# A change to a kernel

A Trainium2 kernel in Tile. Each change is traced through the code before it is run; then its result is given, and at the end why.

## The inputs

From the reference program:

~~~python
D_MODEL = 1024
BATCH = 1
SEQ = 256
DEPTH = 2
BLOCK = 128
A_WIDTH = D_MODEL // 2
A_HEAD_DIM = 64
A_HEADS = A_WIDTH // A_HEAD_DIM
A_KV_HEADS = A_HEADS // 4
WINDOW = 128
B_WIDTH = D_MODEL - A_WIDTH
SSM_GROUP = 16
SSM_GROUPS = B_WIDTH // SSM_GROUP
SSM_STATE = 64
DT_MIN = 0.001
DT_MAX = 0.1
C_WIDTH = D_MODEL
C_HEADS = A_HEADS
C_HEAD_DIM = C_WIDTH // C_HEADS
C_KV_HEADS = C_HEADS // 4
IDX_HEADS = 8
IDX_DIM = 64
TOPK_MAX = 256
NUM_BUCKETS = 32
REL_MAX_DIST = 1024
EPS = 1e-6
NEG_INF = -1e30
EVEN_SPLITS = (A_WIDTH, A_KV_HEADS * A_HEAD_DIM, A_KV_HEADS * A_HEAD_DIM, A_WIDTH, B_WIDTH, B_WIDTH)
ODD_SPLITS = (C_WIDTH, C_KV_HEADS * C_HEAD_DIM, C_KV_HEADS * C_HEAD_DIM, C_WIDTH,
              IDX_HEADS * IDX_DIM, IDX_DIM, IDX_HEADS)
N_EVEN = (DEPTH + 1) // 2
N_ODD = DEPTH // 2
GRID_W = 64
CTX_LEN = 256
N_MIXERS = 2
N_ATTN_LAYERS = (DEPTH + 1) // 2
N_SSM_LAYERS = DEPTH // 2
HEAD_DIM = 64
N_HEADS = D_MODEL // HEAD_DIM
N_KV_HEADS = N_HEADS // 4
def setup_inputs(seed=0):
    out = dict(first_inputs(seed))
    for name, value in second_inputs(seed + 1).items():
        if name != "x":
            out[name + "_2"] = value
    return out
def setup_inputs(seed=0):
    import zlib
    import numpy as np
    out = dict(_drawn_inputs(seed))
    spreads = {}
    factors = {'norm_g': 2.772,
     'ev_q_norm_g': 8.0,
     'ev_k_norm_g': 8.0,
     'ev_sinks': 4.818,
     'ev_ssm_log_dt': 3.976,
     'ev_ssm_a_re': 200.0,
     'ev_ssm_a_im': 4.087,
     'ev_ssm_b_re': 5.222,
     'ev_ssm_b_im': 5.128,
     'ev_ssm_c_re': 5.246,
     'ev_ssm_c_im': 5.494,
     'ev_glu_b': 8.0,
     'od_q_norm_g': 8.0,
     'od_k_norm_g': 8.0,
     'ada_b_2': 3.453,
     'norm_mix_g_2': 2.819,
     'norm_ffn_g_2': 2.704,
     'attn_sinks_2': 64.0,
     'ssm_conv_b_2': 64.0,
     'ssm_D_2': 120.782,
     'ssm_norm_g_2': 23.52}
    for name, (base, spread) in spreads.items():
        noise = np.random.default_rng([zlib.crc32(name.encode()), seed]).standard_normal(out[name].shape)
        drawn = base * np.exp(spread * noise) if base else spread * noise
        out[name] = __import__('jax').numpy.asarray(drawn.astype(out[name].dtype))
    for name, factor in factors.items():
        out[name] = (out[name] * factor).astype(out[name].dtype)
    return out
~~~

## The kernel

This version passes the check below. Parts that the changes do not touch are left out, as marked.

~~~python
import math
from contextlib import ExitStack
import numpy as np
import concourse.bass as bass
import concourse.tile as tile
from concourse import mybir
F32 = mybir.dt.float32
F32R = mybir.dt.float32r
BF16 = mybir.dt.bfloat16
AF = mybir.ActivationFunctionType
ALU = mybir.AluOpType
AX = mybir.AxisListType
# ... lines 13 to 21 left out
LQ = (0, 0, 0)
# ... lines 23 to 35 left out
POF = 'cd'
# ... lines 37 to 43 left out
WX = (3, 2)
# ... lines 45 to 82 left out
def build(tc, A):
    nc = tc.nc
    T, V, S, G, SY = nc.tensor, nc.vector, nc.scalar, nc.gpsimd, nc.sync
    es = ExitStack()
    PS = bass.MemoryType.PSUM
    def D(name):
        return A[name]
    def dram(a, off, ap):
        return bass.AP(tensor=a.tensor, offset=a.offset + off, ap=ap)
    def pool(name, bufs=1, space=None, right=False):
# ... lines 93 to 107 left out
        def tile(self, shape, dtype, tag, name=None):
            return self.p.tile(shape, dtype, tag=tag, bufs=self.bufs[tag], name=name or "pm")
    psx = Banks("psx", {"d": 2, "m": 2})
# ... lines 111 to 113 left out
    def mm(out, l, r, start, stop, mark=None):
        i = T.matmul(out, l, r, start=start, stop=stop)
        if mark is not None:
            marks.setdefault(mark, i.ins)
# ... lines 118 to 120 left out
    for m in range(2):
        t = res.tile([128, 1024], F32, name=f"x{m}")
        SY.dma_start(t, D("x")[0, m * 128:(m + 1) * 128, :])
        xt.append(t)
    misc = con.tile([128, 548], F32, name="misc")
    SY.dma_start(misc, D("c_misc"))
    ident = misc[:, 0:128]
# ... lines 128 to 133 left out
    flip = misc[:, 420:548]
    class Weights:
        def __init__(self, name, raw, hl, eng, stack):
# ... lines 137 to 142 left out
            self.on_pool = 0
# ... lines 144 to 150 left out
        def load(self, parts, a, b):
# ... lines 152 to 155 left out
            with tc.high_priority(offset=WPRI):
                S.activation(h[:, :n], raw[:, :n], AF.Copy)
                (G if self.on_pool > 0 else V).tensor_tensor(l[:, :n], raw[:, :n], h[:, :n].bitcast(F32), op=ALU.subtract)
            self.on_pool -= 1
            return (h[:, :n].rearrange("p (a b) -> p a b", a=a),
                    l[:, :n].rearrange("p (a b) -> p a b", a=a))
    def cols(a, ncols, n0, k0=0, kt=8):
        return [(lambda t: t, dram(a, k0 * 128 * ncols + n0, [[ncols, 128], [128 * ncols, kt], [1, 128]]))]
    cst = ExitStack()
    wx = Weights("x", *WX, SY, es)
    wc = Weights("c", *WC, SY, cst)
# ... lines 167 to 170 left out
    SY.dma_start(gn_r, dram(D("norm_g"), 0, [[128, 16], [1, 128]]))
    for c in range(3):
        wx.ahead.append(wx.fetch(cols(D("ev_w_in"), 2304, 1280 + c * 128), 8, 128))
    ident_b = con.tile([128, 128], BF16, name="ident_b")
    V.tensor_copy(ident_b, ident)
    flip_b = con.tile([128, 128], BF16, name="flip_b")
    V.tensor_copy(flip_b, flip)
# ... lines 178 to 183 left out
    def rows(tile_, r0, name, nrow):
        a = D(name)
        SY.dma_start(tile_[r0:r0 + nrow, :], dram(a, 0, [[128, nrow], [1, 128]]))
    pp = psc.tile([128, 512], F32, tag="m", name="pp")
    T.transpose(pp[:, 0:16], gn_r, ident[:16, :16])
# ... lines 189 to 192 left out
    g_q, g_k, g_oq, g_ok = par[:, 76:77], par[:, 77:78], par[:, 78:79], par[:, 79:80]
    conv_b = par[:, 80:112]
    conv_w = par[:, 128:224]
    def w_plain(a, ncols):
        def src(k0, nk, n0, n):
            return [(lambda t: t, dram(a, k0 * 128 * ncols + n0, [[ncols, 128], [128 * ncols, nk], [1, n]]))]
        return src
    def tok_step(pt, wh, wl, ks, n, actk, kt):
        for mset in ((0,), (1,)) if ks[-1] == kt - 1 else ((0, 1),):
            for k in ks:
                ah, al = actk(k)
                for m in mset:
                    sl = slice(m * 128, (m + 1) * 128)
                    mm(pt[m][:, :n], ah[:, sl], wh[:, k - ks[0]], k == 0, False)
                    mm(pt[m][:, :n], al[:, sl], wh[:, k - ks[0]], False, False)
            for k in ks:
                ah, al = actk(k)
                for m in mset:
                    sl = slice(m * 128, (m + 1) * 128)
                    mm(pt[m][:, :n], ah[:, sl], wl[:, k - ks[0]], False, k == kt - 1)
    def dense_tok(w, src, actk, kt, chunks, evac, ps, tags="ddd"):
        for ci, (n0, n) in enumerate(chunks):
            pt = [ps.tile([128, 512], F32, tag=tags[ci], name=f"pd{ps.k}{m}") for m in range(2)]
            kstep = 1024 // n
            for k0 in range(0, kt, kstep):
                ks = range(k0, min(k0 + kstep, kt))
                wh, wl = w.load(src(k0, len(ks), n0, n), len(ks), n)
                tok_step(pt, wh, wl, ks, n, actk, kt)
            for m in range(2):
                evac(ci, m, pt[m][:, :n], n0)
    def dense_whole(w, src, actk, kt, chunks, evac, ps):
        for ci, (n0, n) in enumerate(chunks):
            pt = [ps.tile([128, 512], F32, tag="d", name=f"pd{ps.k}{m}") for m in range(2)]
            kstep = 1024 // n
            for k0 in range(0, kt, kstep):
                nk = min(kstep, kt - k0)
                raw = w.fetch(src(k0, nk, n0, n), nk, n)[:, :nk * n].rearrange("p (a b) -> p a b", a=nk)
                for k in range(k0, k0 + nk):
                    for m in range(2):
                        mm(pt[m][:, :n], actk(k)[:, m * 128:(m + 1) * 128], raw[:, k - k0], k == 0, k == kt - 1)
            for m in range(2):
                evac(ci, m, pt[m][:, :n], n0)
    def feat_tile(w, parts, actk, kt, out, mark=None):
        feat_tiles(w, parts, kt, [(actk, out)], mark)
    def feat_tiles(w, parts, kt, uses, mark=None):
        wh, wl = w.load(parts, kt, 128)
        for k in range(kt):
# ... lines 240 to 243 left out
        for k in range(kt):
            for i, (actk, out) in enumerate(uses):
                mm(out, wl[:, k], actk(k)[0], False, k == kt - 1 and i == len(uses) - 1)
# ... lines 247 to 254 left out
    def square_sum(key, m, n0, xs, junk):
        if n0 == 0:
            sums[key, m] = (wk.tile([128, 4], F32, tag=f"sq{key}{m}", name="sums"), 0)
        s, j = sums[key, m]
        S.activation(junk[:, :xs.shape[1]], xs, AF.Square, accum_out=s[:, j:j + 1])
# ... lines 260 to 271 left out
    def norm_T(src, a_col, b_col, key, ps, whole=False):
# ... lines 273 to 280 left out
        for kp in range(4):
            p = ps.tile([128, 2, 2, 128], F32, tag="m", name="pnt" + ps.k)
            for a in range(2):
                for m in range(2):
                    k = 2 * kp + a
                    T.transpose(p[:, a, m, :], xn[:, m, k * 128:(k + 1) * 128], ident)
            pv = p.rearrange("p a m t -> p a (m t)")
            if b_col is None:
                for a in range(2):
                    k = 2 * kp + a
                    S.activation(H[:, k], pv[:, a], AF.Identity, scale=a_col[:, k:k + 1])
                    V.scalar_tensor_tensor(L[:, k], pv[:, a], a_col[:, k:k + 1], H[:, k].bitcast(F32),
                                           op0=ALU.mult, op1=ALU.subtract)
            else:
                t = xn[:, :, 256 * kp:256 * kp + 256]
                for a in range(2):
                    k = 2 * kp + a
                    if kp % 2:
                        S.activation(t[:, a], pv[:, a], AF.Identity, scale=a_col[:, k:k + 1], bias=b_col[:, k:k + 1])
# ... lines 300 to 307 left out
    def split(h, l, t):
        S.activation(h, t, AF.Copy)
        V.tensor_tensor(l, t, h.bitcast(F32), op=ALU.subtract)
    A_row = con.tile([128, 64], F32, name="A_row")
    def late_params():
        rp = cx.tile([128, 512], F32, tag="ntc", name="rp")
        pa_r, pb_r, a_diag = rp[:, 0:128], rp[0:96, 128:256], rp[0:64, 256:320]
        a_log, a_pos = rp[0:64, 320:321], rp[0:64, 321:323]
        V.memset(pa_r, 0.0)
        for r0, name, n in ((16, "norm_mix_g_2", 16), (32, "norm_ffn_g_2", 16),
                            (48, "ev_glu_b", 8), (56, "ev_ssm_d", 4), (60, "ssm_norm_g_2", 16),
                            (80, "ssm_conv_b_2", 32)):
            rows(pa_r, r0, name, n)
        for r, name, n in ((76, "ev_q_norm_g", 64), (77, "ev_k_norm_g", 64), (78, "od_q_norm_g", 128),
                           (79, "od_k_norm_g", 128)):
            SY.dma_start(pa_r[r:r + 1, :], dram(D(name), 0, [[0, 1], [0, 128 // n], [1, n]]))
        rows(pb_r, 0, "ssm_conv_w_2", 96)
        pp = psx.tile([128, 512], F32, tag="m")
        T.transpose(pp[:, 0:128], pa_r, ident)
        T.transpose(pp[:, 128:224], pb_r, ident[:96, :96])
        V.tensor_copy(par[:, 16:224], pp[:, 16:224])
        for lo, hi in ((60, 76), (80, 112), (128, 224)):
            V.tensor_scalar(par[:, lo:hi], pp[:, lo:hi], 0.5, None, op0=ALU.mult)
        SY.dma_start(a_log, dram(D("ssm_A_log_2"), 0, [[1, 64], [1, 1]]))
        G.tensor_tensor(a_pos[:, 0:1], ebase[0:64, 0:1], a_log, op=ALU.pow)
        V.tensor_scalar(a_log, a_log, -e_del, 1.0, op0=ALU.mult, op1=ALU.add)
        V.scalar_tensor_tensor(a_pos[:, 1:2], a_pos[:, 0:1], -1.0, a_log, op0=ALU.mult, op1=ALU.mult)
        V.tensor_scalar(a_diag, ident[0:64, 0:64], a_pos[:, 1:2], None, op0=ALU.mult)
        pp = psx.tile([128, 512], F32, tag="m", name="pp")
        mm(pp[:, 0:64], m_le[0:64, 127:128].to_broadcast([64, 128]), a_diag, True, True)
        V.tensor_copy(A_row, pp[:, 0:64])
    def bias_tables():
        t = cx.tile([128, 2048], F32, tag="cfh", name="btab")
        oh, rb, vec = t[0:33, 0:766], t[0:33, 768:776], t[0:8, 776:1542].rearrange("p (i n) -> p i n", i=2)
        SY.dma_start(oh, D("c_oh"))
        SY.dma_start(rb[0:32], D("rel_bias"))
        V.memset(rb[32:33], 1.0)
        sc = scr.tile([2, 8, 383], F32, name="bscr")
        for i in range(2):
            pv = psx.tile([128, 512], F32, tag="m", name="pbv")
            mm(pv[0:8, 0:383], rb, oh[:, i * 383:(i + 1) * 383], True, True)
            V.tensor_copy(vec[:, i], pv[0:8, 0:383])
            SY.dma_start(sc[i], vec[:, i])
        return sc
    def load_bias(t, sc, i, h0=0):
        for dst, off, n in ((t[:, :, 0:256], 0, 256), (t[:, :, 256:384], 128, 128)):
            SY.dma_start(dst, dram(sc, (i * 8 + h0) * 383 + off, [[1, 128], [383, t.shape[1]], [1, n]]))
    def head_norm(p, psrc, nh, dh, out_view, key):
        sq = p.tile([128, 512], F32, tag="th")
        n = nh * dh
        S.activation(sq[:, :n], psrc, AF.Square)
        ss = p.tile([128, 8], F32, tag="hss" + key, bufs=2)
        V.tensor_reduce(ss[:, :nh], sq[:, :n].rearrange("p (h d) -> p h d", h=nh), axis=AX.X, op=ALU.add)
        r = rstd(ss[:, :nh], dh, nh, "h" + key)
        V.tensor_tensor(out_view, psrc.rearrange("p (h d) -> p h d", h=nh),
                        r[:, :, None].to_broadcast([128, nh, dh]), op=ALU.mult)
    def gate_feat(p, dst, srcs, actk):
        for c2 in range(len(srcs) // 2):
            pg = psx.tile([128, 2, 256], F32, tag="d", name="pg")
            for c in range(2):
                feat_tile(wx, srcs[2 * c2 + c], actk, 8, pg[:, c])
            th = p.tile([128, 2, 256], F32, tag="th")
            S.activation(th, pg, AF.Tanh, scale=0.5)
            V.scalar_tensor_tensor(dst[:, 2 * c2:2 * c2 + 2].rearrange("p a b -> p (a b)"),
                                   th.rearrange("p a b -> p (a b)"), 1.0,
                                   pg.rearrange("p a b -> p (a b)"), op0=ALU.add, op1=ALU.mult)
    def even_layer(hook):
        with ExitStack() as st:
            p = st.enter_context(pool("ev"))
            w_in = D("ev_w_in")
            NW = 2304
            actk = norm_T(xt, g_norm[:, 0:8], None, "x", psx)
            wx.on_pool = LP[0]
            uT = p.tile([128, 4, 256], F32, name="uT")
            QT = p.tile([128, 4, 256], F32, name="QT")
            KT = p.tile([128, 256], F32, name="KT")
            Vt = p.tile([128, 2, 128], F32, name="Vt")
            sgb = p.tile([128, 4, 256], F32, name="sgb")
            sga = p.tile([128, 4, 256], F32, name="sga")
            at = st.enter_context(pool("evat"))
# ... lines 388 to 400 left out
            SY.dma_start(ld, dram(D("ev_ssm_log_dt"), 0, [[2, 16], [1, 2]]))
# ... lines 402 to 404 left out
            for i, s in enumerate(("re", "im")):
                SY.dma_start(braw[:, i], dram(D("ev_ssm_b_" + s), 0, [[16, 128], [2048, 16], [1, 16]]))
                SY.dma_start(craw[:, i], dram(D("ev_ssm_c_" + s), 0, [[64, 128], [8192, 4], [1, 64]]))
# ... lines 408 to 414 left out
            T.transpose(pt[:, 0:32], pr, ident[:32, :32])
            T.transpose(pt[:, 32:48], ldx.rearrange("p a b -> p (a b)"), ident[:16, :16])
# ... lines 417 to 429 left out
            V.tensor_tensor(th_l, turn, th_h.bitcast(F32), op=ALU.subtract)
# ... lines 431 to 434 left out
            def wrap(dst):
                V.tensor_scalar(kk, dst, MAGIC, -MAGIC, op0=ALU.add, op1=ALU.add)
                V.tensor_tensor(dst, dst, kk, op=ALU.subtract)
# ... lines 438 to 444 left out
            for i in range(2):
                S.activation(tr[:, i], fr[:, i], AF.Sin, scale=(-6.283185, 6.283185)[i])
# ... lines 447 to 453 left out
            V.reciprocal(rden, rden)
# ... lines 455 to 460 left out
            V.tensor_tensor(f_im, f_im, tmp, op=ALU.subtract)
# ... lines 462 to 465 left out
            bt = p.tile([128, 16, 16], F32, tag="th", name="bt")
# ... lines 467 to 470 left out
            V.tensor_tensor(bb[:, 0], bb[:, 0], bt, op=ALU.subtract)
# ... lines 472 to 475 left out
            for i in range(2):
                for e in range(2):
                    V.tensor_scalar(bd[:, :, e], bb[:, i], par64[:, e:e + 1], None, op0=ALU.mult)
                pt = psx.tile([128, 4, 128], F32, tag="m", name="pbt")
                for j in range(4):
                    T.transpose(pt[:, j], bd[:, 4 * j:4 * j + 4].rearrange("p i e h -> p (i e h)"), ident)
                S.activation(BT[:, i], pt, AF.Copy)
                cd = bd.rearrange("p i e h -> p (i e h)").rearrange("p (j e q) -> p j e q", j=4, e=2)
                for e in range(2):
                    V.tensor_scalar(cd[:, :, e], craw[:, i], par16[:, e:e + 1], None, op0=ALU.mult)
                pt = psx.tile([128, 4, 128], F32, tag="m", name="pct")
                for j in range(4):
                    T.transpose(pt[:, j], cd[:, j].rearrange("p e q -> p (e q)"), ident)
                S.activation(CT[:, i], pt, AF.Copy)
            st0.close()
            for c2 in range(2):
                pu = psx.tile([128, 2, 256], F32, tag="d", name="pu")
# ... lines 493 to 498 stand in the diff
                         dram(w_in, 768 + a * 256 + g * 64, [[NW, 128], [128 * NW, 8], [1, 64]]))
                        for a in range(2)]
            gate_feat(p, sga, [ga_cols(g) for g in range(4)], actk)
# ... lines 502 to 507 stand in the diff
                for jj in range(2):
                    ct, sn = (tabs[:, jj, z_] for z_ in range(2))
                    x1 = xp1
                    i4 = slice(4 * q + 2 * jj, 4 * q + 2 * jj + 2)
                    def hi(z):
                        return z[:, i4, 16:32][:, :, :, None].to_broadcast([128, 2, 16, 16])
                    def lo(z):
                        return z[:, i4, 0:16][:, :, None, :].to_broadcast([128, 2, 16, 16])
                    G.tensor_tensor(ct, hi(cos_), lo(cos_), op=ALU.mult)
                    G.tensor_tensor(x1, hi(sin_), lo(sin_), op=ALU.mult)
                    G.tensor_tensor(ct, ct, x1, op=ALU.subtract)
                    G.tensor_tensor(sn, hi(sin_), lo(cos_), op=ALU.mult)
                    G.tensor_tensor(x1, hi(cos_), lo(sin_), op=ALU.mult)
                    G.tensor_tensor(sn, sn, x1, op=ALU.add)
                    for j in range(2 * jj, 2 * jj + 2):
# ... lines 523 to 532 left out
                        G.tensor_tensor(m1[:, 0], m1[:, 0], m2[:, 1], op=ALU.subtract)
# ... lines 534 to 536 left out
                            V.tensor_tensor_scan(m1[:, ri], mg, m1[:, ri], 0.0, op0=ALU.mult, op1=ALU.add)
                        V.tensor_tensor(m2, m1, sb, op=ALU.mult)
                        for ri in range(2):
                            V.scalar_tensor_tensor(m1[:, ri], m1[:, ri], (1.0, -1.0)[ri], cb[:, ri],
                                                   op0=ALU.mult, op1=ALU.mult)
                        o = py[32 * j:32 * j + 32, 0:256]
                        cs = slice(32 * j, 32 * j + 32)
                        mm(o, CT[:, 0, q, cs], m1[:, 0], True, False)
                        mm(o, CT[:, 1, q, cs], m1[:, 1], False, False)
                        mm(o, CT[:, 0, q, cs], m2[:, 1], False, False)
                        mm(o, CT[:, 1, q, cs], m2[:, 0], False, True)
                y = uT[:, q]
                y2 = xw.tile([128, 256], F32, tag="ntx", name="y2")
                V.scalar_tensor_tensor(y, y, ssm_d[:, q:q + 1], py[:, 0:256], op0=ALU.mult, op1=ALU.add)
                S.activation(y2, y, AF.Square)
                V.tensor_scalar(y2, y2, 0.044715, 1.0, op0=ALU.mult, op1=ALU.add)
# ... lines 553 to 621 stand in the diff
            glL = at.tile([128, 4, 256], F32R, tag="Tt", bufs=2, name="glL")
            for q in range(4):
                split(glH[:, q], glL[:, q], uT[:, q])
            glu_w = D("ev_glu_w")
            hb = p.tile([128, 4], F32, name="hb")
            V.tensor_scalar(hb, glu_b[:, 4:8], 0.5, None, op0=ALU.mult)
            for c in range(4):
                pg = psx.tile([128, 2, 256], F32, tag="d", name="pglu")
                wh, wl = wx.load([(lambda t, z=z: t[:, 4 * z:4 * z + 4], dram(
                    glu_w, z * 512 + c * 128, [[1024, 128], [128 * 1024, 4], [1, 128]])) for z in range(2)], 8, 128)
                for z in range(2):
                    for k in range(4):
                        mm(pg[:, z], wh[:, 4 * z + k], glH[:, k], k == 0, False, f"glu{c}")
                        mm(pg[:, z], wh[:, 4 * z + k], glL[:, k], False, False)
                        mm(pg[:, z], wl[:, 4 * z + k], glH[:, k], False, k == 3)
                tv_ = p.tile([128, 2, 256], F32, tag="th", name="tv_")
                th, v = tv_[:, 0], tv_[:, 1]
                S.activation(th, pg[:, 1], AF.Tanh, scale=0.25, bias=hb[:, c:c + 1])
                V.tensor_scalar(v, pg[:, 0], 0.5, glu_b[:, c:c + 1], op0=ALU.mult, op1=ALU.add)
                V.scalar_tensor_tensor(v, th, 1.0, v, op0=ALU.add, op1=ALU.mult)
                V.scalar_tensor_tensor(v, v, 0.25, sgb[:, c], op0=ALU.mult, op1=ALU.mult)
                split(yH[:, 4 + c], yL[:, 4 + c], v)
            ssm.close()
            w_out = D("ev_w_out")
            def wo_src(k0, nk, n0, n):
                if k0 >= 4:
                    return w_plain(w_out, 1024)(k0, nk, n0, n)
                return [((lambda t, a=a: t[a * 64:(a + 1) * 64]),
                         dram(w_out, (a * 256 + k0 * 64) * 1024 + n0, [[1024, 64], [64 * 1024, nk], [1, n]]))
                        for a in range(2)]
            dense_tok(wx, wo_src, lambda k: (yH[:, k], yL[:, k]), 8, OUTC, add_x, psx, EVTAG)
            return sc_b
    def add_x(ci, m, ps_, n0):
        xs = xt[m][:, n0:n0 + ps_.shape[1]]
        V.tensor_tensor(xs, xs, ps_, op=ALU.add)
        square_sum("x", m, n0, xs, ps_)
    def odd_layer(sc_b):
        with ExitStack() as st:
            p = st.enter_context(pool("od"))
            w_in = D("od_w_in")
            NW = 3144
            actk = norm_T(xt, g_norm[:, 8:16], None, "x", psx)
            wx.on_pool = LP[1]
            qiT = p.tile([128, 4, 256], F32, tag="Tto", bufs=2, name="qiT")
            for c2 in range(2):
                pu = psx.tile([128, 2, 256], F32, tag="d", name="pqi")
                for c in range(2):
                    feat_tile(wx, cols(w_in, NW, 2560 + (2 * c2 + c) * 128), actk, 8, pu[:, c])
                S.activation(qiT[:, 2 * c2:2 * c2 + 2], pu, AF.Copy)
# ... lines 671 to 673 left out
            feat_tile(wx, [((lambda t, e=e: t[:, :, e * 64:e * 64 + 64]), dram(
                w_in, 3072, [[NW, 128], [128 * NW, 8], [1, 64]])) for e in range(2)], actk, 8, pu[:, 0])
            feat_tile(wx, cols(w_in, NW, 3016), actk, 8, pu[:, 1])
            S.activation(kwT, pu, AF.Copy)
            wi = p.tile([128, 2, 8], F32, name="wi")
            pt = psx.tile([128, 512], F32, tag="m", name="pwi")
            for m in range(2):
                T.transpose(pt[:, m * 128:(m + 1) * 128], wiT[:, m * 128:(m + 1) * 128], ident)
# ... lines 682 to 687 left out
            for t in (1, 0):
                n = 128 * (t + 1)
                qs = slice(t * 128, t * 128 + 128)
                sc = p.tile([128, 256], F32, tag="score")
                per = 512 // n
                for h0 in range(0, 8, 2 * per):
                    pls = [psx.tile([128, per, n], F32, tag="m", name=f"pli{e}") for e in range(2)]
                    for k in range(per):
                        for e in range(2):
                            r = slice(64 * e, 64 * e + 64)
                            mm(pls[e][:, k], qiT[r, h0 // 2 + k, qs], kiT[r, 0:n], True, True)
                    rel = []
                    for e in range(2):
                        rl = p.tile([128, per, n], F32, tag="PTo", bufs=2, name="rl")
                        S.activation(rl, pls[e], AF.Relu, scale=0.125)
                        rel.append(rl)
                    for k in range(per):
# ... lines 705 to 714 left out
            QT = p.tile([128, 8, 256], F32, name="QTo")
            KT = p.tile([128, 2, 256], F32, name="KTo")
            Vt = p.tile([128, 2, 256], F32, name="Vto")
            def q_evac(ci, m, pq, n0):
                ms = slice(m * 128, (m + 1) * 128)
                qn = p.tile([128, 4, 128], F32, tag="qno")
                nh = 4 if ci < 2 else 2
                head_norm(p, pq[:, 0:nh * 128], nh, 128, qn[:, 0:nh], "o")
                pt = psx.tile([128, 4, 128], F32, tag="m", name="pqt")
                for h in range(nh):
                    T.transpose(pt[:, h], qn[:, h], flip if ci < 2 else ident)
                if ci < 2:
                    S.activation(QT[:, 4 * ci:4 * ci + 4, ms], pt, AF.Identity, scale=g_oq)
                else:
                    S.activation(KT[:, :, ms], pt[:, 0:2], AF.Identity, scale=g_ok)
                    V.tensor_copy(Vt[:, m], pq[:, 256:512])
            dense_tok(wx, w_plain(w_in, NW), actk, 8, ((0, 512), (512, 512), (1024, 512)), q_evac, psx)
            sg = p.tile([128, 8, 256], F32, name="sgo")
            gate_feat(p, sg, [cols(w_in, NW, 1536 + c * 128) for c in range(8)], actk)
            yH = act.tile([128, 8, 256], F32R, tag="hx", name="yHo")
            yL = act.tile([128, 8, 256], F32R, tag="lx", name="yLo")
            scale = float(128 ** -0.5)
            for a in range(2):
                Tz = p.tile([128, 4, 384], F32, tag="Tzo", name="Tzo")
                load_bias(Tz, sc_b, 1, 4 * a)
                for t in (1, 0):
                    n = 128 * (t + 1)
                    qs = slice(t * 128, t * 128 + 128)
                    per = 512 // n
                    Tt = p.tile([128, 4, 256], F32, tag="Tto", bufs=2)
                    for g0 in range(0, 4, per):
                        pl = psx.tile([128, per, n], F32, tag="m", name="plo")
                        for g in range(per):
                            mm(pl[:, g], QT[:, 4 * a + g0 + g, qs], KT[:, a, 0:n], True, False)
                            mm(pl[:, g], flip_b, sel[t], False, True)
                        V.scalar_tensor_tensor(Tt[:, g0:g0 + per, 0:n], pl, scale,
                                               Tz[:, g0:g0 + per, 0:256] if t else Tz[:, g0:g0 + per, 256:384],
                                               op0=ALU.mult, op1=ALU.add)
                    mx = p.tile([128, 4, 4], F32, tag="mxo", bufs=2)
                    V.reduce_max(mx[:, 0], Tt[:, :, 0:n], axis=AX.X)
                    V.tensor_scalar(mx[:, 1], mx[:, 0], -1.0, None, op0=ALU.mult)
                    for g in range(4):
                        S.activation(Tt[:, g, 0:n], Tt[:, g, 0:n], AF.Exp, bias=mx[:, 1, g:g + 1],
                                     accum_out=mx[:, 2, g:g + 1])
                    V.reciprocal(mx[:, 3], mx[:, 2])
                    for g in range(4):
                        V.tensor_scalar(Tt[:, g, 0:n], Tt[:, g, 0:n], mx[:, 3, g:g + 1], None, op0=ALU.mult)
                    po = psx.tile([128, 4, 128], F32, tag="d", name="poo")
                    for kt in range(t + 1):
                        PT = p.tile([128, 4, 128], F32, tag="PTo", bufs=2)
                        pt = psx.tile([128, 4, 128], F32, tag="m", name="ppt")
                        for g in range(4):
                            T.transpose(pt[:, g], Tt[:, g, kt * 128:(kt + 1) * 128], flip)
                        S.activation(PT, pt, AF.Copy)
                        mm(po, Vt[:, kt, a * 128:(a + 1) * 128], PT, kt == 0, kt == t)
                    o = p.tile([128, 4, 128], F32, tag="qno", name="o")
                    V.tensor_tensor(o, po, sg[:, 4 * a:4 * a + 4, qs], op=ALU.mult)
                    S.activation(yH[:, 4 * a:4 * a + 4, qs], o, AF.Copy, scale=0.5)
                    V.scalar_tensor_tensor(yL[:, 4 * a:4 * a + 4, qs], o, 0.5,
                                           yH[:, 4 * a:4 * a + 4, qs].bitcast(F32),
                                           op0=ALU.mult, op1=ALU.subtract)
            dense_tok(wx, w_plain(D("od_w_out"), 1024), lambda k: (yH[:, k], yL[:, k]), 8,
                      OUTC, add_x, psx, EVTAG)
    cT = con.tile([128, 8, 32], F32, name="cT")
    def cond_columns():
        cr2 = cx.tile([16, 256], F32, tag="adaev", name="crows")
        cr, th = cr2[:, 0:128], cr2[:, 128:256]
        rows(cr, 0, "c_2", 8)
        SY.dma_start(cr[8:16], dram(D("c_ctx_2"), 0, [[128, 8], [1, 128]]))
        S.activation(th, cr, AF.Tanh, scale=0.5)
        V.scalar_tensor_tensor(th, th, 1.0, cr, op0=ALU.add, op1=ALU.mult)
        pt = psc.tile([128, 512], F32, tag="m", name="pcc")
        T.transpose(pt[:, 0:16], th, ident[:16, :16])
# ... lines 788 to 797 left out
    def ada_put(i, pt, off):
        ev = cx.tile([128, 256], F32, tag="adaev", name="adaev")
        S.activation(ev, pt[:, 0:256], AF.Copy)
        for v in range(2):
            SY.dma_start(dram(ada_rows(i)[0], v * 6144 + off, [[256, 4], [1, 256]]), ev[v:128:32, :])
    def ada_pe(i, grp):
        pt = psc.tile([128, 512], F32, tag="s", name="pada")
        for k in range(8):
# ... lines 806 to 810 left out
            SY.dma_start(raw, dram(D("ada_w_2"), (i * 1024 + k * 128) * 6144 + grp * 1024, [[6144, 128], [1, 1024]]))
            for q in range(4):
                T.matmul(pt[32 * q:32 * q + 32, 0:256], cT[:, k, :], raw[:, q * 256:(q + 1) * 256],
                         start=k == 0, stop=k == 7, tile_position=(0, 32 * q))
        ada_put(i, pt, grp * 1024)
    def ada_finish(i, g0, g1):
        mt = mod[i]
        s1, s2 = mod_rows[i]
        n = (g1 - g0) * 8
        rb = cx.tile([96, 256], F32, tag="adaev", name="rb")
        r, b = rb[:, 0:128], rb[:, 128:256]
        for v in range(2):
            SY.dma_start(r[n * v:n * v + n], dram(s1, v * 6144 + g0 * 1024, [[128, n], [1, 128]]))
            SY.dma_start(b[n * v:n * v + n], dram(D("ada_b_2"), i * 6144 + g0 * 1024, [[128, n], [1, 128]]))
        V.tensor_tensor(r[:2 * n], r[:2 * n], b[:2 * n], op=ALU.add)
        for v in range(2):
            SY.dma_start(dram(s2, v * 6144 + g0 * 1024, [[128, n], [1, 128]]), r[n * v:n * v + n])
        pt = psc.tile([128, 512], F32, tag="m", name="padt")
        T.transpose(pt[:, 0:2 * n], r[:2 * n], ident[:2 * n, :2 * n])
        V.tensor_copy(mt[:, :, g0:g1].rearrange("p v w k -> p v (w k)"),
                      pt[:, 0:2 * n].rearrange("p (v n) -> p v n", v=2))
        for w_, g in ((1, g_mix), (4, g_ffn)):
            if g0 <= w_ < g1:
# ... lines 834 to 836 left out
    def gate_row(p, i, v, w, tag):
        t = p.tile([128, 1024], F32, tag=tag)
        SY.dma_start(t, dram(mod_rows[i][1], v * 6144 + w * 1024, [[0, 128], [1, 1024]]))
        return t
    def add_gated(xs, grow, key, last=True, apart=0):
        hold = [None]
        def f(ci, m, ps_, n0):
            n = ps_.shape[1]
            sl = slice(n0, n0 + n)
            if n0 % 512 == 0 or not apart:
                hold[0] = xpool[key][0].tile([128, 512], F32, tag="nt" + key, name="ag")
            z = n0 % 512 if apart else 0
# ... lines 849 to 851 left out
            if last:
                square_sum(key, m, n0, xs[m][:, sl], t if apart else ps_)
# ... lines 854 to 856 left out
    def ffn(p, w, xs, i, v, key, ps, tag, halves, gate={}, amid=None):
        mt = mod[i]
        grow = gate_row(p, i, v, 5, tag + "g")
        actk = norm_T(xs, mt[:, v, 4], mt[:, v, 3], key, ps)
        if key == "x":
            w.on_pool = LP[3 + i]
        wg, wu, wd = (D(n) for n in ("ffn_w_gate_2", "ffn_w_up_2", "ffn_w_down_2"))
        o = i * 1024 * 2816
        j0 = 0
        for nh in halves:
            H = p.tile([128, nh, 256], F32R, tag=tag + "h", name="fh")
            L = p.tile([128, nh, 256], F32R, tag=tag + "l", name="fl")
            for j in range(nh):
                pg = ps.tile([128, 2, 256], F32, tag="d", name=f"pffn{ps.k}")
                for z, wz in enumerate((wg, wu)):
                    with after(gate.get(j0 + j)):
                        feat_tile(w, [(lambda t: t, dram(wz, o + (j0 + j) * 128, [[2816, 128], [128 * 2816, 8], [1, 128]]))],
                                  actk, 8, pg[:, z], f"f{key}{i}{j0 + j}")
                th = xpool[key][0].tile([128, 256], F32, tag="fth" + key, bufs=2)
                S.activation(th, pg[:, 0], AF.Tanh, scale=0.5)
                V.scalar_tensor_tensor(th, th, 1.0, pg[:, 0], op0=ALU.add, op1=ALU.mult)
                V.scalar_tensor_tensor(th, th, 0.5, pg[:, 1], op0=ALU.mult, op1=ALU.mult)
                split(H[:, j], L[:, j], th)
                if amid and j0 + j in amid:
                    amid[j0 + j]()
            def src(k0, nk, n0, n, j0=j0):
                return [(lambda t: t, dram(wd, o + (j0 + k0) * 128 * 1024 + n0, [[1024, 128], [128 * 1024, nk], [1, n]]))]
            if key == "x" and i == 1 and j0 + nh == 22:
                final["g"] = xw.tile([128, 2, 1024], F32, tag="xn", name="fg")[:, 0]
                final["o"] = p.tile([128, 2, 1024], F32, name="fo")
                SY.dma_start(final["g"], dram(D("final_norm_g_2"), 0, [[0, 128], [1, 1024]]))
            dense_tok(w, src, lambda k, H=H, L=L: (H[:, k], L[:, k]), nh, OUTC,
# ... lines 889 to 891 left out
    SY.dma_start(sink0, dram(D("attn_sinks_2"), 0, [[0, 128], [1, 16]]))
    nsink0 = con.tile([128, 16], F32, name="nsink0")
    V.tensor_scalar(nsink0, sink0, -1.0, None, op0=ALU.mult)
    def qkv_evac(p, QT, KT, Vt, rope, ps, key):
        def f(ci, m, pq, n0):
            ms = slice(m * 128, (m + 1) * 128)
            pt = ps.tile([128, 4, 128], F32, tag="m", name="pqt")
            if rope is None:
                qn = p.tile([128, 4, 2, 64], F32, tag="ntc" if key == "c" else "qnx", name="qn")
                if ci < 2:
                    S.activation(qn.rearrange("p r e d -> p e r d"), pq.rearrange("p (e r d) -> p e r d", e=2, r=4),
                                 AF.Copy)
                else:
                    S.activation(qn[:, 0:2].rearrange("p r e d -> p (r e d)"), pq[:, 0:256], AF.Copy)
            else:
                nh = 8 if ci < 2 else 4
                qn = p.tile([128, 4, 2, 64], F32, tag="ntc" if key == "c" else "qnx", name="qn")
                m2 = p.tile([128, 8, 64], F32, tag="qm" + key)
                m1 = p.tile([128, 8, 64], F32, tag="ql" + key)
                pv = pq[:, 0:nh * 64].rearrange("p (h d) -> p h d", h=nh)
                V.tensor_tensor(m1[:, :nh], pv, rope[:, m, 0, None, :].to_broadcast([128, nh, 64]), op=ALU.mult)
                p2 = pq[:, 0:nh * 64].rearrange("p (h z f) -> p h z f", z=2, f=16)
# ... lines 914 to 919 left out
                if ci < 2:
                    V.tensor_tensor(qn.rearrange("p r e d -> p e r d"),
                                    m1.rearrange("p (e r) d -> p e r d", e=2),
                                    m2.rearrange("p (e r) d -> p e r d", e=2), op=ALU.add)
                else:
                    V.tensor_tensor(qn[:, 0:2].rearrange("p r e d -> p (r e) d"), m1[:, :4], m2[:, :4], op=ALU.add)
            n = 4 if ci < 2 else 2
            for r in range(n):
                T.transpose(pt[:, r], qn[:, r].rearrange("p e d -> p (e d)"), ident)
            if key == "x":
                if ci < 2:
                    for e in range(2):
                        stack(QT[:, ci, e, :, ms], QT[:, ci, e, :, ms], pt, e)
                else:
                    keys_in(QT, KT, slice(256 + m * 128, 384 + m * 128), pt[:, 0:2])
                    V.tensor_copy(Vt[:, m], pq[:, 256:512])
                return
            if ci < 2:
                S.activation(QT[:, 4 * ci:4 * ci + 4, ms], pt, AF.Copy)
            else:
                S.activation(KT[:, :, ms], pt[:, 0:2], AF.Copy)
                V.tensor_copy(Vt[:, m], pq[:, 256:512])
        return f
    def rows_of(e):
        return slice(64 * e, 64 * e + 64)
    def stack(h, l, t, e):
        a, b = rows_of(e), rows_of(1 - e)
        S.activation(h[a], t[a], AF.Copy)
        V.tensor_tensor(l[b], t[a], h[a].bitcast(F32), op=ALU.subtract)
    def keys_in(QT, KT, ks, t):
        KH, KL = KT
        for e in range(2):
            a, b = rows_of(e), rows_of(1 - e)
            S.activation(KH[a, :, e, ks], t[a], AF.Copy)
            S.activation(KH[b, :, e, ks], t[a], AF.Copy)
            V.tensor_tensor(KL[a, :, e, ks], t[a], KH[a, :, e, ks].bitcast(F32), op=ALU.subtract)
            V.tensor_tensor(KL[b, :, e, ks], t[a], KH[a, :, e, ks].bitcast(F32), op=ALU.subtract)
    def attend(P2, p, QT, keys, vals, m, oH, oL, key, tl, tt, to, between=None):
        n = 128 * len(keys)
        per = min(2, 512 // n)
        ms = slice(m * 128, (m + 1) * 128)
        for b in range(2):
            sk, nsk = (t[:, 8 * b:8 * b + 8].rearrange("p (e r) -> p e r", e=2) for t in (sink0, nsink0))
            for r0 in (0, 2):
                P = P2[r0 // 2]
                mx = p.tile([128, 5, 2, 2], F32, tag="mx" + key, bufs=2)
                for r1 in range(0, 2, per):
                    pl = [tl[0].tile([128, per, n], F32, tag=tl[1], name=f"pl{e}{key}") for e in range(2)]
                    for r in range(per):
                        for e in range(2):
                            rw = rows_of(e)
                            ki = 0
                            if key == "x":
# ... lines 973 to 975 left out
                                mm(o, QT[:, b, e, r0 + r1 + r, ms], KH[:, b, e], True, False, f"{key}{m}{b}{r0}")
                                mm(o, QT[:, b, e, r0 + r1 + r, ms], KL[:, b, e], False, not masks)
# ... lines 978 to 980 left out
                            while ki < len(keys):
# ... lines 982 to 985 left out
                                mm(o, QT[rw, 4 * b + r0 + r1 + r, ms], kT[rw, b, t * 128:(t + w) * 128], True,
# ... lines 987 to 990 left out
                    rs = slice(r1, r1 + per)
                    for e in range(2):
                        V.reduce_max(mx[:, 0, e, rs], pl[e], axis=AX.X)
                    V.scalar_tensor_tensor(mx[:, 1, :, rs], mx[:, 0, :, rs], -0.125, nsk[:, :, r0 + r1:r0 + r1 + per],
                                           op0=ALU.mult, op1=ALU.min)
                    for r in range(per):
                        for e in range(2):
                            S.activation(P[:, e, r1 + r], pl[e][:, r], AF.Exp, scale=0.125,
                                         bias=mx[:, 1, e, r1 + r:r1 + r + 1], accum_out=mx[:, 2, e, r1 + r:r1 + r + 1])
# ... lines 1000 to 1011 left out
                po = to[0].tile([128, 2, 128], F32, tag=to[1], name="poc" + key)
                for ki in range(len(keys)):
# ... lines 1014 to 1017 left out
                    PT = p.tile([128, 2, 2, 128], F32, tag="PT" + key, bufs=2)
# ... lines 1019 to 1046 left out
    def ctx_qkv():
# ... lines 1048 to 1053 left out
        actk = norm_T(ctxt, mt[:, 1, 1], mt[:, 1, 0], "c", psc, bool(F32C))
        QT = cx.tile([128, 8, 256], F32, tag="cfh", name="QcT")
# ... lines 1056 to 1058 left out
        wc.on_pool = LQ[2]
# ... lines 1060 to 1062 left out
    def ctx_attend():
        QT = cst_["QT"]
# ... lines 1065 to 1087 left out
    def x_attention():
        with ExitStack() as st:
# ... lines 1090 to 1101 left out
            QT = p.tile([128, 2, 2, 4, 256], F32R, name="QxT")
            KT = (p.tile([128, 2, 2, 512], F32R, name="KxH"), p.tile([128, 2, 2, 512], F32R, name="KxL"))
            keys_in(QT, KT, slice(0, 256), KcT)
            Vt = p.tile([128, 2, 256], F32, name="Vx")
            dense_tok(wx, w_plain(w_qkv, 1536), actk, 8, ((1024, 512), (0, 512), (512, 512)),
                      lambda ci, m, pq, n0: qkv_evac(p, QT, KT, Vt, rope, psx, "x")((2, 0, 1)[ci], m, pq, n0), psx)
            oH = act.tile([128, 8, 256], F32R, tag="hx", name="oHx")
            oL = act.tile([128, 8, 256], F32R, tag="lx", name="oLx")
# ... lines 1110 to 1128 left out
    V.tensor_tensor(m_gt, m_ge, ident, op=ALU.subtract)
    m_lt = con.tile([128, 128], F32, name="m_lt")
    V.tensor_tensor(m_lt, m_le, ident, op=ALU.subtract)
# ... lines 1132 to 1147 left out
        pt = ps.tile([128, 512], F32, tag="m", name="pdtt")
# ... lines 1149 to 1154 left out
        V.tensor_scalar(acc, e, 2.0, None, op0=ALU.add)
        V.reciprocal(acc, acc)
        V.tensor_tensor(e, e, acc, op=ALU.mult)
        V.tensor_tensor(z2, e, e, op=ALU.mult)
# ... lines 1159 to 1161 left out
        V.scalar_tensor_tensor(acc, acc, 1.0, e, op0=ALU.add, op1=ALU.mult)
        V.tensor_scalar(y, y, 0.0, None, op0=ALU.max)
# ... lines 1164 to 1169 left out
        S.activation(t, pc, AF.Identity, scale=conv_w[:, 32 + ch:33 + ch], bias=conv_b[:, ch:ch + 1])
# ... lines 1171 to 1175 left out
        V.scalar_tensor_tensor(out, out, 1.0, t, op0=ALU.add, op1=ALU.mult)
# ... lines 1177 to 1184 left out
        actk = norm_T(ctxt, mt[:, 1, 1], mt[:, 1, 0], "c", psc)
# ... lines 1186 to 1196 left out
        V.tensor_tensor(cwt, cwt, dt, op=ALU.mult)
    def x_ssm():
        with ExitStack() as st:
# ... lines 1200 to 1206 left out
            def PT(t):
                return psx if t[0] == "x" else psc
            yH = p.tile([128, 16, 256], F32R, name="ysH")
            yL = p.tile([128, 16, 256], F32R, name="ysL")
# ... lines 1211 to 1289 left out
            for g in range(8):
# ... lines 1291 to 1320 left out
                for c in range(2):
# ... lines 1322 to 1327 left out
                    po = PT(POF).tile([128, 2, 256], F32, tag=POF[1], name="poff")
# ... lines 1329 to 1333 left out
                    (V if TAD == "V" else G).tensor_tensor(t[:, 0], t[:, 0], t[:, 1], op=ALU.add)
                    (V if TAD == "V" else G).tensor_tensor(t[:, 0], t[:, 0], xf[c][:, 1], op=ALU.add)
# ... lines 1336 to 1381 left out
    sc_b = even_layer(lambda i: [f() for f in hooks[i]])
# ... lines 1383 to 1412 left out
~~~

## The check

Each version is built for the chip and then run in the instruction-level simulator with its race detector on. The run must end, and the outputs must be finite and agree with the reference within bounds. A version can fail by a data race, a semaphore race, a deadlock, NaN or inf, wrong values, a read of memory that it has not written, or a refusal by the build. The simulator fills memory that was never written with NaN and refuses most reads of bytes that still belong to an earlier tile. Tile gives a tile its slot at its first write; tiles of one tag take their slots in the order in which the code first writes them, while other ready work may be reordered; a deadlock over slots is found when the kernel is built.

## Change 1, to the kernel above

~~~diff
--- before.py
+++ after.py
@@ -493,6 +493,24 @@
                 for c in range(2):
                     feat_tile(wx, cols(w_in, NW, 1280 + (2 * c2 + c) * 128), actk, 8, pu[:, c])
                 S.activation(uT[:, 2 * c2:2 * c2 + 2], pu, AF.Copy)
+            def q_evac(ci, m, pq, n0):
+                qn = p.tile([128, 4, 2, 64], F32, tag="qn", bufs=1)
+                if ci == 0:
+                    head_norm(p, pq, 8, 64, qn.rearrange("p g a d -> p a g d"), "e")
+                    pt = psx.tile([128, 4, 128], F32, tag="m", name="pqt")
+                    for g in range(4):
+                        T.transpose(pt[:, g], qn[:, g].rearrange("p a d -> p (a d)"), flip)
+                    S.activation(QT[:, :, m * 128:(m + 1) * 128], pt, AF.Identity, scale=g_q)
+                else:
+                    kn = qn[:, 0]
+                    head_norm(p, pq[:, 0:128], 2, 64, kn, "e")
+                    V.tensor_copy(Vt[:, m], pq[:, 128:256])
+                    pt = psx.tile([128, 4, 128], F32, tag="m", name="pkt")
+                    T.transpose(pt[:, 0], kn.rearrange("p a d -> p (a d)"), ident)
+                    S.activation(KT[:, m * 128:(m + 1) * 128], pt[:, 0], AF.Identity, scale=g_k)
+            wx.on_pool = LQ[0]
+            dense_tok(wx, w_plain(w_in, NW), actk, 8, ((0, 512), (512, 256)), q_evac, psx)
+            wx.on_pool = LQ[1]
             gate_feat(p, sgb, [cols(w_in, NW, 1792 + c * 128) for c in range(4)], actk)
             def ga_cols(g):
                 return [((lambda t, a=a: t[:, :, a * 64:(a + 1) * 64]),
@@ -502,6 +520,51 @@
             late_params()
             sc_b = bias_tables()
             sl = ssm.enter_context(pool("ssl"))
+            yH = act.tile([128, 8, 256], F32R, tag="hx", name="yH")
+            yL = act.tile([128, 8, 256], F32R, tag="lx", name="yL")
+            sink = at.tile([128, 8], F32, name="sink")
+            SY.dma_start(sink, dram(D("ev_sinks"), 0, [[0, 128], [1, 8]]))
+            def attention(m):
+                n = 128 * (m + 1)
+                per = 512 // n
+                ms = slice(m * 128, (m + 1) * 128)
+                po = psx.tile([128, 512], F32, tag="d", name=f"po{m}")
+                for a in range(2):
+                    r = slice(a * 64, a * 64 + 64)
+                    Tt = at.tile([128, 4, n], F32, tag="Tt", bufs=2, name="Tt")
+                    SY.dma_start(Tt, dram(sc_b, 4 * a * 383 + (0 if m else 128), [[1, 128], [383, 4], [1, n]]))
+                    for g0 in range(0, 4, per):
+                        lg = psx.tile([128, per, n], F32, tag="d", name="plg")
+                        for g in range(per):
+                            mm(lg[:, g], QT[r, g0 + g, ms], KT[r, 0:n], True, True)
+                        V.scalar_tensor_tensor(Tt[:, g0:g0 + per], lg, 0.125, Tt[:, g0:g0 + per],
+                                               op0=ALU.mult, op1=ALU.add)
+                    mx = at.tile([128, 5, 4], F32, tag="mx", bufs=2)
+                    skb = sink[:, 4 * a:4 * a + 4]
+                    V.reduce_max(mx[:, 0], Tt, axis=AX.X)
+                    V.tensor_tensor(mx[:, 0], mx[:, 0], skb, op=ALU.max)
+                    V.tensor_scalar(mx[:, 1], mx[:, 0], -1.0, None, op0=ALU.mult)
+                    V.tensor_tensor(mx[:, 2], skb, mx[:, 0], op=ALU.subtract)
+                    S.activation(mx[:, 2], mx[:, 2], AF.Exp)
+                    for g in range(4):
+                        S.activation(Tt[:, g], Tt[:, g], AF.Exp, bias=mx[:, 1, g:g + 1],
+                                     accum_out=mx[:, 3, g:g + 1])
+                    V.tensor_tensor(mx[:, 4], mx[:, 3], mx[:, 2], op=ALU.add)
+                    V.reciprocal(mx[:, 4], mx[:, 4])
+                    for g in range(4):
+                        S.activation(Tt[:, g], Tt[:, g], AF.Copy, scale=mx[:, 4, g:g + 1])
+                    for kt in range(m + 1):
+                        pt = psx.tile([128, 4, 128], F32, tag="d", name="ppt")
+                        for g in range(4):
+                            T.transpose(pt[:, g], Tt[:, g, kt * 128:(kt + 1) * 128], flip)
+                        PT = at.tile([128, 4, 128], F32, tag="PT", bufs=2)
+                        S.activation(PT, pt, AF.Copy)
+                        mm(po[r], Vt[:, kt, r], PT, kt == 0, kt == m)
+                t = p.tile([128, 4, 128], F32, tag="th", name="ao")
+                V.tensor_tensor(t, po.rearrange("p (g t) -> p g t", g=4), sga[:, :, ms], op=ALU.mult)
+                S.activation(yH[:, 0:4, ms], t, AF.Copy, scale=0.5)
+                V.scalar_tensor_tensor(yL[:, 0:4, ms], t, 0.5, yH[:, 0:4, ms].bitcast(F32),
+                                       op0=ALU.mult, op1=ALU.subtract)
             tabs = xw.tile([128, 2, 2, 2, 16, 16], F32, tag="xn", name="tabs")
             for q in range(4):
                 py = psx.tile([128, 512], F32, tag="m", name="py")
@@ -553,69 +616,8 @@
                 V.tensor_tensor(y2, y2, y, op=ALU.mult)
                 S.activation(y2, y2, AF.Tanh, scale=math.sqrt(2 / math.pi))
                 V.scalar_tensor_tensor(y, y2, 1.0, y, op0=ALU.add, op1=ALU.mult)
-            def q_evac(ci, m, pq, n0):
-                qn = p.tile([128, 4, 2, 64], F32, tag="qn", bufs=1)
-                if ci == 0:
-                    head_norm(p, pq, 8, 64, qn.rearrange("p g a d -> p a g d"), "e")
-                    pt = psx.tile([128, 4, 128], F32, tag="m", name="pqt")
-                    for g in range(4):
-                        T.transpose(pt[:, g], qn[:, g].rearrange("p a d -> p (a d)"), flip)
-                    S.activation(QT[:, :, m * 128:(m + 1) * 128], pt, AF.Identity, scale=g_q)
-                else:
-                    kn = qn[:, 0]
-                    head_norm(p, pq[:, 0:128], 2, 64, kn, "e")
-                    V.tensor_copy(Vt[:, m], pq[:, 128:256])
-                    pt = psx.tile([128, 4, 128], F32, tag="m", name="pkt")
-                    T.transpose(pt[:, 0], kn.rearrange("p a d -> p (a d)"), ident)
-                    S.activation(KT[:, m * 128:(m + 1) * 128], pt[:, 0], AF.Identity, scale=g_k)
-            wx.on_pool = LQ[0]
-            dense_tok(wx, w_plain(w_in, NW), actk, 8, ((0, 512), (512, 256)), q_evac, psx)
-            wx.on_pool = LQ[1]
-            yH = act.tile([128, 8, 256], F32R, tag="hx", name="yH")
-            yL = act.tile([128, 8, 256], F32R, tag="lx", name="yL")
-            sink = at.tile([128, 8], F32, name="sink")
-            SY.dma_start(sink, dram(D("ev_sinks"), 0, [[0, 128], [1, 8]]))
-            for m in (1, 0):
-                n = 128 * (m + 1)
-                per = 512 // n
-                ms = slice(m * 128, (m + 1) * 128)
-                po = psx.tile([128, 512], F32, tag="d", name=f"po{m}")
-                for a in range(2):
-                    r = slice(a * 64, a * 64 + 64)
-                    Tt = at.tile([128, 4, n], F32, tag="Tt", bufs=2, name="Tt")
-                    SY.dma_start(Tt, dram(sc_b, 4 * a * 383 + (0 if m else 128), [[1, 128], [383, 4], [1, n]]))
-                    for g0 in range(0, 4, per):
-                        lg = psx.tile([128, per, n], F32, tag="d", name="plg")
-                        for g in range(per):
-                            mm(lg[:, g], QT[r, g0 + g, ms], KT[r, 0:n], True, True)
-                        V.scalar_tensor_tensor(Tt[:, g0:g0 + per], lg, 0.125, Tt[:, g0:g0 + per],
-                                               op0=ALU.mult, op1=ALU.add)
-                    mx = at.tile([128, 5, 4], F32, tag="mx", bufs=2)
-                    skb = sink[:, 4 * a:4 * a + 4]
-                    V.reduce_max(mx[:, 0], Tt, axis=AX.X)
-                    V.tensor_tensor(mx[:, 0], mx[:, 0], skb, op=ALU.max)
-                    V.tensor_scalar(mx[:, 1], mx[:, 0], -1.0, None, op0=ALU.mult)
-                    V.tensor_tensor(mx[:, 2], skb, mx[:, 0], op=ALU.subtract)
-                    S.activation(mx[:, 2], mx[:, 2], AF.Exp)
-                    for g in range(4):
-                        S.activation(Tt[:, g], Tt[:, g], AF.Exp, bias=mx[:, 1, g:g + 1],
-                                     accum_out=mx[:, 3, g:g + 1])
-                    V.tensor_tensor(mx[:, 4], mx[:, 3], mx[:, 2], op=ALU.add)
-                    V.reciprocal(mx[:, 4], mx[:, 4])
-                    for g in range(4):
-                        S.activation(Tt[:, g], Tt[:, g], AF.Copy, scale=mx[:, 4, g:g + 1])
-                    for kt in range(m + 1):
-                        pt = psx.tile([128, 4, 128], F32, tag="d", name="ppt")
-                        for g in range(4):
-                            T.transpose(pt[:, g], Tt[:, g, kt * 128:(kt + 1) * 128], flip)
-                        PT = at.tile([128, 4, 128], F32, tag="PT", bufs=2)
-                        S.activation(PT, pt, AF.Copy)
-                        mm(po[r], Vt[:, kt, r], PT, kt == 0, kt == m)
-                t = p.tile([128, 4, 128], F32, tag="th", name="ao")
-                V.tensor_tensor(t, po.rearrange("p (g t) -> p g t", g=4), sga[:, :, ms], op=ALU.mult)
-                S.activation(yH[:, 0:4, ms], t, AF.Copy, scale=0.5)
-                V.scalar_tensor_tensor(yL[:, 0:4, ms], t, 0.5, yH[:, 0:4, ms].bitcast(F32),
-                                       op0=ALU.mult, op1=ALU.subtract)
+                if q in (1, 2):
+                    attention(2 - q)
             hook(0)
             hook(1)
             glH = at.tile([128, 4, 256], F32R, tag="Tt", bufs=2, name="glH")
~~~

### Trace

1. Hunks in order.
   - Hunk 1 (old 493) puts `q_evac`, `wx.on_pool = LQ[0]`, `dense_tok(... ((0, 512), (512, 256)) ...)` and `wx.on_pool = LQ[1]` after the `uT` loop and before `gate_feat(p, sgb, ...)`. It touches `QT`, `KT`, `Vt`, psx tags "d" and "m", p tags "qn" and "th", and the scales `g_q`, `g_k`.
   - Hunk 2 (old 502), after `late_params()` and `bias_tables()`, allocates `yH`, `yL` and `sink`, loads `sink`, and turns the attention loop body into `attention(m)`.
   - Hunk 3 (old 553) deletes both old blocks and adds `if q in (1, 2): attention(2 - q)`, so m=1 comes after q=1 and m=0 after q=2.

2. Weight stream for hunk 1. Three fetches sit in `wx.ahead`, for columns 1280, 1408 and 1536. The `uT` loop still loads first, at 1280 + (2·c2 + c)·128 for four chunks, so the prefetches meet their own consumer. The q load follows as a plain fetch. `LQ = (0, 0, 0)` makes `on_pool` 0 for q and for the gates after it, so `l` goes to `V` through `(G if self.on_pool > 0 else V)`. Both operands are in SBUF, and either engine may do it.

3. PSUM in hunk 1. For ci=0, `pt` takes two "d" tiles, which `psx = Banks("psx", {"d": 2, "m": 2})` provides. The `pu` tiles before them end at `S.activation(uT[...], pu, AF.Copy)`. `q_evac` then takes one "m" tile per m (`pqt` or `pkt`), freed by the activation. No cycle of slots shows here.

4. Operands of `q_evac`, m=0, ci=0. `head_norm` reads `pq` and writes `qn`. The transposes read `qn` and `flip`, and `flip` comes from the `misc` load at the start. Next is `S.activation(QT[:, :, 0:128], pt, AF.Identity, scale=g_q)`. The pointer scale is `g_q = par[:, 76:77]`. Who writes column 76 of `par` before this read?

5. Following `par`. The printed writers of columns from 16 up are both in `late_params`: `V.tensor_copy(par[:, 16:224], pp[:, 16:224])` and the 0.5 scalings of 60:76, 80:112 and 128:224. Columns 76 and 77 come from the DMAs of row 76 `"ev_q_norm_g"` and row 77 `"ev_k_norm_g"` into `pa_r`, then the transpose. The setup transpose fills only `pp[:, 0:16]` from `gn_r`, the `norm_g` rows. Its copy into `par` lies in the left-out lines 189 to 192, but that `pp` holds nothing for column 76.

6. Position of the call. Hunk 2's context shows `late_params()` at old line 502, after both `gate_feat` calls. Old `q_evac` stood at old 556, after it. New `q_evac` stands before `gate_feat(p, sgb, ...)`, hence before `late_params()`. Could Tile make the read wait for that write? Tile tracks dependencies in traced order: the read comes first, so the later `tensor_copy` is a write-after-read that waits for the activations. The read therefore precedes the write on every schedule.

7. All trips: ci=0, m=0 and m=1 read column 76; ci=1, m=0 and m=1 read column 77 through `scale=g_k`. All four read unwritten columns of a `con` tile. ScalarE computes `func(scale * in + bias)` (the Trainium skill, ScalarE activation page), so a NaN scale makes all of `QT` and `KT` NaN if the run goes on. `ssm_d`, also in `par`, is still read after `late_params()`.

8. Hunk 2. Before attention reads them, `sga` is complete from `gate_feat`, `sc_b` from `bias_tables()`, and `sink` from its own DMA. `yH` and `yL` get their first writes in `attention(1)`, after every printed use of `actk`. Nothing further fails here.

9. Hunk 3. Attention's banks are all "d": `po` is held while one `lg` or `ppt` turns over in the other slot, so two suffice. `py`, tag "m", is last read by the `scalar_tensor_tensor` into `y`, before `attention` is called. `2 - q` gives 1 then 0, so both token halves of `yH[:, 0:4]` are filled before `dense_tok(wx, wo_src, ...)`. `glL` takes tag "Tt" after both calls. The interleaving itself closes.

10. Weighing. The certain fault is the read of `par[:, 76:78]` ahead of its only printed writer. It is met at the first `QT` activation, before any attention or output, and no other place failed. It shows as a read of never-written memory; NaN in `QT` is its consequence. An unseen initialisation of `par` would turn it into wrong values, but nothing printed has one. The forecast is a failure by unwritten read.

Verdict before the run: it reads memory that it has not written, or goes out of bounds (chance of passing: 3 in 100).

### Result

The version read memory that it had not written, or went out of bounds.

~~~text
RuntimeError: Attempt to read data for sbuf tensor par_111 (id: 17) accessed memory that's uninitialized
~~~

## Trying a fix

Steps 4 to 7 of the trace found this fault. The `par` of tensor `par_111` is the tile behind `g_q = par[:, 76:77]` and `g_k`, which the moved `q_evac` reads before `late_params()` writes columns 76 and 77; the id 17 is only the tensor's.

~~~diff
--- before.py
+++ after.py
@@ -509,4 +509,5 @@
                     T.transpose(pt[:, 0], kn.rearrange("p a d -> p (a d)"), ident)
                     S.activation(KT[:, m * 128:(m + 1) * 128], pt[:, 0], AF.Identity, scale=g_k)
+            late_params()
             wx.on_pool = LQ[0]
             dense_tok(wx, w_plain(w_in, NW), actk, 8, ((0, 512), (512, 256)), q_evac, psx)
@@ -518,5 +519,4 @@
                         for a in range(2)]
             gate_feat(p, sga, [ga_cols(g) for g in range(4)], actk)
-            late_params()
             sc_b = bias_tables()
             sl = ssm.enter_context(pool("ssl"))
~~~

`late_params()` now writes columns 16 to 223 of `par` before `dense_tok` calls `q_evac`. Every line it moves over is printed, and none writes its operands. Its two "m" tiles and the `rp` tile end inside it, so no slot stays held and no space is added. The remaining risk is a second fault in the interleaved attention: a tile from a left-out line that holds a tag of `at` across the `q` loop. That seems unlikely. Chance of passing: 85 in 100.

The patched version passed the check.

The run confirms that the early call fills the scales in time and that the interleaved attention passes; the patched version was not run on a chip. The patch cures the fault and keeps both moves, but queues the "m" tiles of `late_params()` before those of `q_evac`. "Every line it moves over is printed" is false: the helpers it passes run left-out lines (152 to 155 in `load`, 240 to 243 in `feat_tiles`), and `rstd` is not printed, so that no such line writes its operands was assumed.

## Why change 1 failed

The deciding rule, that a version can fail by a read of memory that it has not written, comes from the check. Tile orders accesses as the code traces them, so the later `tensor_copy` into `par` could only wait behind the reads. Before the change `q_evac` stood after `late_params()`, and that order alone protected the two scales.

A chip would be harmed too (not run): whatever bytes lay in `par` would scale Q and K.

The trace in hindsight. Steps 4 to 6 decided it and hold: the pointer scale, its writer, and the read placed before the call. Recounted: prefetch columns 1280, 1408 and 1536 match the first three `uT` loads; four evacuations read the scales; `2 - q` gives 1, then 0. Step 5 rested partly on the left-out lines 189 to 192, and step 10 left open an unseen initialisation of `par`; the message settles that some element read was unwritten. Steps 8 and 9 found no fault in the interleaved attention, and the patched version passes with that interleaving kept.

To carry over. When a block moves earlier past a call that fills parameters, resolve each parameter view that the block reads, such as a scale or a bias, to its columns and find the write that fills them before the new position; Tile orders a later write behind an earlier read, never ahead of it.
